# A change to a kernel

A Trainium2 kernel in raw Bass. Each change is traced through the code before it is run; then its result is given, and at the end why.

## The inputs

From the reference program:

~~~python
D_MODEL = 1024
BATCH = 1
SEQ = 128
DEPTH = 2
DEC_BATCH = 1
DEC_SEQ = 128
PAST_LEN = 128
GRID_W = 64
ROPE_THETA = 10000.0
NORM_EPS = 1e-6
Q_BLOCK = 128
RET_HEADS = 4
RET_QK_DIM = 64
RET_V_DIM = 64
RET_CHUNK = 128
DIFF_HEADS = 4
DIFF_QK_DIM = 32
DIFF_V_DIM = 2 * DIFF_QK_DIM
MLA_HEADS = 8
MLA_Q_LORA = 256
MLA_KV_LORA = 128
MLA_NOPE_DIM = 64
MLA_ROPE_DIM = 32
MLA_V_DIM = 64
RET_QK_W = RET_HEADS * RET_QK_DIM
RET_V_W = RET_HEADS * RET_V_DIM
DIFF_QK_W = DIFF_HEADS * 2 * DIFF_QK_DIM
DIFF_V_W = DIFF_HEADS * DIFF_V_DIM
MLA_V_W = MLA_HEADS * MLA_V_DIM
MIX_W = RET_V_W + DIFF_V_W + MLA_V_W
IN_SPLITS = (RET_QK_W, RET_QK_W, RET_V_W, RET_V_W, DIFF_QK_W, DIFF_QK_W, DIFF_V_W, MLA_Q_LORA, MLA_KV_LORA, MLA_ROPE_DIM)
IN_W = sum(IN_SPLITS)
N_EXPERTS = 64
TOP_K = 6
N_GROUPS = 8
TOPK_GROUPS = 4
EXPERT_FF = 256
SHARED_FF = 256
ROUTED_SCALE = 2.5
EXPERT_BLOCK = 128
kernel_name = 'hybrid_ret_diff_mla_moe_dit_step'
~~~

The reference program's inputs, by name, type and shape:

~~~text
x_prompt: float32 [1, 128, 1024]
x_sample: float32 [1, 128, 1024]
cache_diff_k: float32 [1, 2, 4, 128, 64]
cache_diff_v: float32 [1, 2, 4, 128, 64]
cache_mla_ckv: float32 [1, 2, 128, 128]
cache_mla_kpe: float32 [1, 2, 128, 32]
state_ret_fwd: float32 [1, 2, 4, 64, 64]
state_ret_bwd: float32 [1, 2, 4, 64, 64]
c: float32 [1, 1024]
c_ctx: float32 [1024]
w_ada: float32 [2, 1024, 6144]
b_ada: float32 [2, 6144]
norm_mix: float32 [2, 1024]
norm_ffn: float32 [2, 1024]
norm_final: float32 [1024]
w_in: float32 [2, 1024, 2208]
ret_decay_fwd: float32 [2, 4]
ret_decay_bwd: float32 [2, 4]
diff_lambda: float32 [2, 4, 32]
diff_subln: float32 [2, 64]
mla_q_norm: float32 [2, 256]
mla_w_uq: float32 [2, 256, 768]
mla_kv_norm: float32 [2, 128]
mla_w_ukv: float32 [2, 128, 1024]
w_out: float32 [2, 1024, 1024]
router_w: float32 [2, 1024, 64]
router_bias: float32 [2, 64]
exp_w_gate: float32 [2, 64, 1024, 256]
exp_w_up: float32 [2, 64, 1024, 256]
exp_w_down: float32 [2, 64, 256, 1024]
sh_w_gate: float32 [2, 1024, 256]
sh_w_up: float32 [2, 1024, 256]
sh_w_down: float32 [2, 256, 1024]
~~~

## The kernel

This version passes the check below. Parts that the changes do not touch are left out, as marked.

~~~python
import math
from contextlib import ExitStack
import numpy as np
import concourse.bass as bass
from concourse import mybir
F32 = mybir.dt.float32
BF16 = mybir.dt.bfloat16
I32 = mybir.dt.int32
U32 = mybir.dt.uint32
ALU = mybir.AluOpType
ACT = mybir.ActivationFunctionType
AX = mybir.AxisListType
P = 128
D = 1024
NC_ = D // P
G = 2
T = G * P
DEPTH = 2
EPS = 1e-6
GRID_W = 64
ROPE_THETA = 10000.0
RET_H, RET_D = 4, 64
DIF_H, DIF_D, DIF_V = 4, 32, 64
MLA_H, MLA_N, MLA_R, MLA_V = 8, 64, 32, 64
MLA_QK = MLA_N + MLA_R
Q_LORA, KV_LORA = 256, 128
IN_W = 2208
E = 64
GROUPS = 8
TOP_G, TOP_K = 4, 6
FF = 256
ROUTED_SCALE = 2.5
FIXED = 4
TURNS = 10
QUAD_CAP, PAIR_CAP = 32, 64
ROUNDS = 2 + 2 * TURNS
PER_TURN = 6
UP_TURN, DOWN_TURN = 1, 2
ARENA = 18816
TAKEN, NEVER = 3.0e38, -3.0e38
def quad_at(m):
    return FIXED + PER_TURN * m
def pair_at(m):
    return FIXED + PER_TURN * m + 4
CONSTS = ["ident", "ones", "cols", "rot_d", "cos_d", "sin_d", "fwd", "bwd", "before", "iota",
          "order"]
EARLY = 3
SMALL_W = G * NC_ + DEPTH * 6 * NC_ + 4 * NC_
EARLY_W = EARLY * P + SMALL_W
CO = {n: P * i + (SMALL_W if i >= EARLY else 0) for i, n in enumerate(CONSTS)}
COL = {"i+1": 0, "C-i": 1, "C-1-i": 2, "i": 3, "eps": 4, "sel": 5, "first": 13, "sum": 14, "cap": 16}
FIRST_W = len(CONSTS) * P + SMALL_W
ROWS_TO = 4 * 512 + DEPTH * (64 + 64 + KV_LORA + Q_LORA + 128 + 8)
LATE_W = ROWS_TO + P + 2 * MLA_R
def angles(dim):
    i = np.arange(P)
    freqs = ROPE_THETA ** (-np.arange(0, dim // 2, 2, dtype=np.float32) / (dim // 2))
    ar = (i // GRID_W)[:, None] * freqs[None, :].astype(np.float32)
    ac = (i % GRID_W)[:, None] * freqs[None, :].astype(np.float32)
    return np.concatenate([ar, ar, ac, ac], axis=-1).astype(np.float32)
def latent_tables():
    ang = angles(MLA_R)
    sign = np.repeat(np.array([-1.0, 1.0, -1.0, 1.0], np.float32), MLA_R // 4)
    cos, sin = np.cos(ang), np.sin(ang) * sign
    rows = np.zeros((P, P), np.float32)
    rows[MLA_N:MLA_QK], rows[MLA_QK:] = cos.T, sin.T
    return np.concatenate([rows, cos, sin], axis=1)
def shape_constants():
    AT = {n: k for k, n in enumerate(CONSTS)}
# ... lines 70 to 108 left out
ADA_AT = [{"P3": [4, 5], "P4": [6], "UQ": [7], "M": [8, 9], "P0a": [10], "P0b": [11], "P1a": [12, 13], "P1b": [14, 15]},
          {"P3": [17], "P4": [18], "UQ": [19], "M": [20], "P0a": [21], "P0b": [22], "P1b": [23]}]
ADA_NORM = {2: 16}
ADA_BY = [4, 6]
THIRD = 2048
LOADED_EARLY = [(("w_in", 0, 2), ("chunks", 0, 2)), (("w_in", 0, 3), ("chunks", 0, 2)), (("mla", 0, 0), ("ada", 0, 6)),
# ... lines 115 to 117 left out
    def ada(l, *places):
        out.extend(("ada", n // 12, n % 12) for at in places for n in ADA_AT[l].get(at, []))
# ... lines 120 to 139 left out
def load_order(used):
    out = list(used)
    for piece, ahead_of in LOADED_EARLY:
        out.remove(piece)
        out.insert(out.index(ahead_of), piece)
    return out
def trunk(nc, t, out):
    ctx = ExitStack()
    with ctx:
        def sb(name, shape, dt=F32):
            return ctx.enter_context(nc.sbuf_tensor(name, shape, dt))
        def sem(name):
            return ctx.enter_context(nc.semaphore(name))
        RING = 4
# ... lines 154 to 158 left out
        xn, hT = xh[:, 0], xh[:, 1]
# ... lines 160 to 182 left out
        small = sb("small", [P, 512])
# ... lines 184 to 187 left out
        def carve(n, name=None):
            at[0] += n
            assert at[0] <= ARENA, at[0]
            return arena[:, at[0] - n:at[0]]
        def split(ap, *sizes):
            o, parts = 0, []
            for n in sizes:
                parts.append(ap[:, o:o + n])
                o += n
            return parts
# ... lines 198 to 220 left out
        shift_sum = arena[:, G * NC_ * E:G * NC_ * E + G * E]
# ... lines 222 to 275 left out
        PS = ctx.enter_context(nc.psum_tensor("PS", [P, 8, 512], F32))
        def C(name, w=P, parts=P):
            return cst[0:parts, CO[name]:CO[name] + w]
        def col(name, w=1):
            o = CO["cols"] + COL[name]
            return cst[:, o:o + w]
        ident = C("ident")
        def r_bias(l):
            return rows[:, l, 0:64]
        def r_subln(l):
            return rows[:, l, 64:128]
        def r_kvn(l):
            return rows[:, l, 128:128 + KV_LORA]
        def r_qn(l):
            return rows[:, l, 256:256 + Q_LORA]
        def r_lam(l):
            return rows[:, l, 512:640]
        def r_dec(l):
            return rows[:, l, 640:648]
        def bc(ap, axis, n):
            u = ap.unsqueeze(axis)
            s = list(u.shape)
            s[axis] = n
            return u.to_broadcast(s)
        names = """const_in x_in small_in gain_in router_in router_done weights_used store_done
            gate_done up_done down_done sh_down order_ready sh_dn_in fixed_dn_in last_fixed_in
            quad_gate_in quad_up_in quad_dn_in pair_gate_in pair_up_in pair_dn_in
            cond_ready caches_placed
            tables_in chunk_r chunk_sel chunk_amp ada_r ada_sel ada_mod
            sq_ready sq_summed ss_ready std_ready rstd_ready rstd_spread xn_ready h_a h_d amp_ready
            proj qk_ready rv_ready dq_ready dk_ready cq_raw latent_std cqn_ready ckvn_ready
            decay_args decay_exps
# ... lines 308 to 317 left out
        S = {n: sem(n) for n in names}
# ... lines 319 to 347 left out
        UQ, UKV = 2 * MLA_H * P, MLA_H * (MLA_N + MLA_V)
        def w_ada_view(it):
            _, l, q = it
            third, quarter = divmod(q, 4)
            return t["w_ada"][l].rearrange("(p c) n -> p c n", c=NC_)[:, 2 * quarter:2 * quarter + 2,
                                                                      third * THIRD:(third + 1) * THIRD]
# ... lines 354 to 356 left out
        def ada_here(step, l, *places):
            for at in places:
                for n in ADA_AT[l].get(at, []):
                    step(n)
        PIECE_AT = {2: 1, 3: 2, 0: 3, 1: 4}
        def projected(eng, l, k, part):
            if part == 0:
                eng.wait_ge(S["proj"], 4 * l + PIECE_AT[k])
            else:
                eng.wait_ge(S["weights_used"], number[("w_in", l, k)] + 1)
        STEPS = (((0, 1), (2, 3), (4, 5), (6,), (7,)), ((0, 1), (2, 3), (4, 5), (6, 7)))
        def steps_of(k):
            return STEPS[(k + 1) % 2]
        def x_steps(k):
            return sum(len(steps_of(i)) for i in range(1, k + 1))
        SECOND_D = 3
        def h_d_count(k, c):
            return (k // 2) * (NC_ + SECOND_D) + (k % 2) * NC_ + (min(c + 1, SECOND_D) if k % 2 else c + 1)
        def k_bank(h):
            return 1 + h % 3
        def value_bank(l, g):
            return (2 if l == 0 else 4) + g
        def v_bank(k):
            return (5, 4, 6)[k]
        def wo_bank(c):
            return (0, 0, 1, 1, 3, 3, 6, 7)[c]
        UNITS = 6
        NEG_MAX, SUM, MAX, INV_SUM = range(4)
        def maps_of(i):
            return 8 if i % 3 == 0 else 4
        def unit_bank(i):
            return 2 * (i % 2)
        def unit_scale(i):
            return (DIF_D if i < 3 else MLA_QK) ** -0.5
        def map_at(i, j):
            w = 8 * P // maps_of(i)
            return PS[:, unit_bank(i) + j % 2, j // 2 * w:j // 2 * w + w]
        def unit_small(i, what):
            o = 340 + 16 * what + 8 * (i % 2)
            return small[:, o:o + maps_of(i)]
        def chain(eng, own):
            count = [0]
            def link(ins):
                count[0] += 1
                ins.then_inc(own, 1)
                eng.wait_ge(own, count[0])
            told = {}
            def settle(name):
                told[name] = told.get(name, 0) + 1
                eng.wait_ge(S[name], told[name])
            return link, settle
        def over_flag(eng, l):
            eng.wait_ge(S["flag_ready"], l + 1)
            return eng.value_load(flag_i[0:1, l:l + 1], min_val=0, max_val=1)
        BEFORE = 1
        OW = 2
        GATHERED, UPPED, TURNED, DOWNED, PE_STEPS = BEFORE + 1, BEFORE + 3, BEFORE + 4, BEFORE + 5, 6
        def expert_in(sp, l, at):
            return sp.value_load(order_i[0:1, l, at], min_val=0, max_val=E - 1)
# ... lines 416 to 433 left out
        def _(sp):
            def gate_or_up(l, x, half):
                return t[f"exp_w_{('gate', 'up')[half]}"][l, bass.ds(x, 1)].rearrange("e (p c) n -> (e p) (c n)", c=NC_)
            def down(l, x):
                return t["exp_w_down"][l, bass.ds(x, 1)].rearrange("e (p j) n -> (e p) (j n)", j=2)
            def gu_block(j, l, half):
                if j == RING:
                    return (fifth_gate, fifth_up)[half]
                if j == RING - 1 and half == 1:
                    return fourth_up
                return gu[:, expert_slot[l][j], half * NC_ * FF:(half + 1) * NC_ * FF]
            def dn_block(j):
                return (dn[:, j] if j < RING - 1 else (fourth_dn, fifth_dn)[j - RING + 1]).rearrange("p j n -> p (j n)")
            def load_fixed(j, l):
                slot = expert_slot[l][j]
                for half in range(2):
                    sp.dma_start(gu_block(j, l, half), gate_or_up(l, j, half)).then_inc(gu_loaded[slot], 16)
            def load_fixed_dn(j, l):
                sp.dma_start(dn_block(j if j < RING - 1 else RING), down(l, j)).then_inc(S["fixed_dn_in"], 16)
            def load_quad(j, l, x, part):
                if part == 2:
                    sp.dma_start(dn_block(j), down(l, x)).then_inc(S["quad_dn_in"], 16)
                else:
                    sp.dma_start(gu_block(j, l, part), gate_or_up(l, x, part)
                                 ).then_inc(S["quad_up_in" if part else "quad_gate_in"], 16)
            def load_pair(j, l, x, part):
                if part == 2:
                    sp.dma_start(dn_block(j), down(l, x)).then_inc(S["pair_dn_in"], 16)
                else:
                    sp.dma_start(gu_block(j, l, part), gate_or_up(l, x, part)
                                 ).then_inc(S["pair_up_in" if part else "pair_gate_in"], 16)
            sp.dma_start(xT[:, :, :].rearrange("p c t -> p (c t)"), t["packed_x"]).then_inc(S["x_in"], 16)
            sp.dma_start(cst[:, 0:EARLY_W], t["packed_first"][:, 0:EARLY_W]).then_inc(S["const_in"], 16)
            for l in range(DEPTH):
# ... lines 468 to 547 left out
                load_pair(RING, l, xf, 2)
                def turn_loads(m, at, last=False):
                    xl = expert_in(sp, l, at(pair_at(0) + 1))
                    xs = [expert_in(sp, l, at(quad_at(1) + j)) for j in range(4)]
# ... lines 552 to 570 left out
                with sp.Fori(0, TURNS - 2) as m:
                    turn_loads(m, lambda x: bass.ds(m * PER_TURN + x, 1))
                m = TURNS - 2
                xf = turn_loads(m, lambda x: slice(m * PER_TURN + x, m * PER_TURN + x + 1), last=True)
                xl = expert_in(sp, l, slice(pair_at(TURNS - 1) + 1, pair_at(TURNS - 1) + 2))
                for part in range(3):
# ... lines 577 to 600 left out
        def _(act):
            link, settle = chain(act, S["act_own"])
            A = nc.scalar.activation
# ... lines 604 to 607 left out
            def ada(n):
                if n % 4 < 3:
                    return
                act.wait_ge(S["weights_used"], number[items_ada[n]] + 1)
                if n // 4 == 1:
                    act.wait_ge(S["chunk_sel"], 4)
                else:
                    act.wait_ge(S["ada_sel"], n // 4 - 1)
                A(rada[:, :], PS[:, 7, :], ACT.Copy).then_inc(S["ada_r"], 1)
                settle("ada_r")
            def norm(k):
                if k % 2:
                    A(small[:, 500:501], col("eps"), ACT.Sqrt)
                for b, cs in enumerate(steps_of(k)):
                    if k == 0:
                        act.wait_ge(S["x_in"], 16)
                    else:
                        act.wait_ge(S["x_bank"], x_steps(k - 1) + b + 1)
                    A(hT[:, cs[0]:cs[-1] + 1, :], xT[:, cs[0]:cs[-1] + 1, :], ACT.Square).then_inc(S["sq_ready"], len(cs))
                act.wait_ge(S["ss_ready"], k + 1)
                sums = (small[:, 0:G], PS[:, 5, 0:2 * G:2]) if k % 2 else (small[:, 0:T], PS[:, 5, 0:T])
                A(*sums, ACT.Sqrt, bias=col("eps"), scale=1.0 / D).then_inc(S["std_ready"], 1)
                if k in ADA_NORM:
                    ada(ADA_NORM[k])
                l, w = divmod(k, 2)
                if k > 0:
                    act.wait_ge(S["amp_ready"], k)
                if k % 2:
                    A(small[:, 501:502], col("eps"), ACT.Sigmoid)
                for c in range(NC_):
                    if k == 0 and c % 2 == 0:
                        act.wait_ge(S["weights_used"], number[("chunks", 0, c // 2)] + 1)
                        if c > 0:
                            act.wait_ge(S["chunk_sel"], c // 2)
                        A(rada[:, :], PS[:, 7, :], ACT.Copy).then_inc(S["chunk_r"], 1)
                        act.wait_ge(S["chunk_amp"], c // 2 + 1)
                    act.wait_ge(S["xn_ready"], NC_ * k + c + 1)
                    for g in range(2 if k % 2 and c >= SECOND_D else 1):
                        ins = A(hT[:, c, g * P:g * P + P], xn[:, c, g * P:g * P + P], ACT.Identity, scale=amp[:, w, c, g:g + 1],
                                bias=mod[:, l, 3 * w, c, g:g + 1])
                    ins.then_inc(S["h_a"], 1)
                    if k % 2 and c == SECOND_D - 1:
                        act.wait_ge(S["logits_ready"], l + 1)
                        A(score, score, ACT.Sigmoid).then_inc(S["sig_exp"], 1)
            for l in range(DEPTH):
                U0 = UNITS * l
                def exps(i):
                    act.wait_ge(S["nb_ready"], U0 + i + 1)
                    w = 8 * P // maps_of(i)
                    for j in range(maps_of(i)):
                        ins = A(prob[:, i % 2, j * w:j * w + w], map_at(i, j), ACT.Exp,
                                bias=unit_small(i, NEG_MAX)[:, j:j + 1], scale=unit_scale(i),
                                accum_out=unit_small(i, SUM)[:, j:j + 1])
                    ins.then_inc(S["exp_done"], 1)
                def turned_maps(i):
                    act.wait_ge(S["dt_turned"], 3 * l + i + 1)
                    A(probT[:, i % 2, 0:4], PS[:, unit_bank(i), :].rearrange("p (t q) -> p t q", t=4),
                      ACT.Copy).then_inc(S["dt_out"], 1)
                def odd_half(i):
                    act.wait_ge(S["pt_turned"], 2 * (3 * l + i - 2))
                    A(probT[:, i % 2, 4:8], PS[:, unit_bank(i) + 1, :].rearrange("p (t q) -> p t q", t=4),
                      ACT.Copy).then_inc(S["pt_odd"], 1)
                def store(dst, src):
                    act.dma_start(dst, src).then_inc(S["store_done"], 16)
                    stores.append(dst)
# ... lines 673 to 680 left out
                def values_and_latent(g):
                    projected(act, l, 3, g)
                    bank = value_bank(l, g)
                    link(A(squares, PS[:, bank, 256:512], ACT.Square, accum_out=small[:, 304 + g:305 + g]))
                    A(dv_tok[:, g], PS[:, bank, 0:256], ACT.Copy)
                    A(cqn[:, g], PS[:, bank, 256:512], ACT.Copy).then_inc(S["cq_raw"], 1)
# ... lines 687 to 716 left out
                def queries(b):
                    act.wait_ge(S["uq"], 4 * l + b + 1)
                    A(qmT[:, 2 * b:2 * b + 2, :], PS[:, 5 - b % 2, :].rearrange("p (h t) -> p h t", h=2),
                      ACT.Copy).then_inc(S["qm_ready"], 1)
# ... lines 721 to 764 left out
                def value_and_gate(g):
                    projected(act, l, 1, g)
                    A(v_tok[:, g], PS[:, 5 - g, 0:256], ACT.Copy)
                    A(rgate[:, g], PS[:, 5 - g, 256:512], ACT.Silu).then_inc(S["rv_ready"], 1)
# ... lines 769 to 794 left out
                def results(n):
                    half = slice(64 * n, 64 * n + 64)
                    return A(yy[:, :, half], PS[:, 7 - n, :].rearrange("p (t c) -> p c t", c=NC_), ACT.Copy)
# ... lines 798 to 803 left out
                A(shs, PS[:, 6, :].rearrange("p (j t) -> p j t", j=2), ACT.Silu).then_inc(S["sh_silu"], 1)
                def hidden_and_results(m, u, last=False):
                    act.wait_ge(S["up_done"], m * 2 + (r0 + u + 1))
                    A(sact, PS[:, 5, 0:FF], ACT.Silu).then_inc(S["silu_ready"], 1)
                    if not last:
                        act.wait_ge(S["gathered"], m * 4 + (2 * (g0 + u + 1) + 1))
                        A(xg[:, 0:4], PS[:, 4, :].rearrange("p (c t) -> p c t", c=4), ACT.Copy).then_inc(S["xg_a"], 1)
                    for n in range(2):
                        act.wait_ge(S["down_a" if n == 0 else "down_done"], m * 2 + (r0 + u + 1))
                        results(n).then_inc(S["y_out"], 1)
# ... lines 814 to 825 left out
                              ).then_inc(o["xg"], 1)
                            act.wait_ge(o["pe"], e * (PE_STEPS * OW) + (PE_STEPS * w + UPPED))
                            A(sact, PS[:, 5, 0:FF], ACT.Silu).then_inc(o["silu"], 1)
                            for n in range(2):
                                act.wait_ge(o["pe"], e * (PE_STEPS * OW) + (PE_STEPS * w + DOWNED + n))
                                results(n).then_inc(o["y"], 1)
                hidden_and_results(TURNS - 1, 3, last=True)
            A(small[:, 500:501], col("eps"), ACT.Sqrt)
            for b in range(4):
                half, g = divmod(b, 2)
                act.wait_ge(S["turned_y"], b + 1)
                A(hT[:, 2 * b:2 * b + 2, :].rearrange("p c t -> p (c t)"), PS[:, 4 + 2 * g + half, :], ACT.Square,
                  accum_out=small[:, 2 * g + half:2 * g + half + 1]).then_inc(S["sq_ready"], 1)
            act.wait_ge(S["y_ms"], 1)
            A(small[:, 6:8], small[:, 4:6], ACT.Sqrt, bias=col("eps"), scale=1.0 / D).then_inc(S["std_ready"], 1)
            act.wait_ge(S["rstd_ready"], DEPTH + 1)
            act.wait_ge(S["y_gained"], 1)
            A(y_tok[:, 0], y_gained, ACT.Copy, scale=small[:, 6:7]).then_inc(S["y_prompt"], 1)
            settle("y_prompt")
            act.dma_start(out["y_prompt"][0], y_tok[:, 0]).then_inc(S["store_done"], 16)
            act.wait_ge(S["store_done"], 16 * (stores_in_layer * DEPTH + 2))
        @block.vector
        def _(v):
            link, settle = chain(v, S["dve_own"])
            tt, ts, stt = v.tensor_tensor, v.tensor_scalar, v.scalar_tensor_tensor
            v.wait_ge(S["x_in"], 16)
            v.wait_ge(S["const_in"], 16)
            def ada(third):
                la, q = divmod(third, 3)
                v.wait_ge(S["ada_sel"], third)
                tt(mod[:, la, 2 * q:2 * q + 2], PS[:, 6, 0:32].rearrange("p (s c g) -> p s c g", s=2, g=G),
                   bc(b_ada[:, la, 2 * q:2 * q + 2], 3, G), ALU.add).then_inc(S["ada_mod"], 1)
                v.wait_ge(S["ada_mod"], third + 1)
            def ada_lag(l, *places):
                for at in places:
                    for n in ADA_AT[l].get(at, []):
                        if n % 4 == 0 and n not in ada_flushed:
                            ada(n // 4 - 1)
            def amplify(k):
                l, w = divmod(k, 2)
                v.wait_ge(S["ada_mod"], (1, 4, 4, 6)[k])
                if k >= 2:
                    v.wait_ge(S["h_a"], NC_ * (k - 1))
                stt(amp[:, w], mod[:, l, 3 * w + 1], 1.0, bc(gains[:, 2 * w + l], 2, G), ALU.add,
                    ALU.mult).then_inc(S["amp_ready"], 1)
                settle("amp_ready")
            def norm(k):
                v.wait_ge(S["std_ready"], k + 1)
                l, w = divmod(k, 2)
                if k % 2:
                    v.reciprocal(small[:, G:2 * G], small[:, 0:G]).then_inc(S["rstd_ready"], 1)
                    link(v.tensor_copy(shift_sum, PS[:, 2, 0:G * E]))
                    v.wait_ge(S["rstd_spread"], l + 1)
                    factors = PS[:, 5, T:2 * T]
                else:
                    link(v.reciprocal(small[:, 0:T], small[:, 0:T]))
                    factors = small[:, 0:T]
                def normed(c):
                    tt(xn[:, c], xT[:, c], factors, ALU.mult).then_inc(S["xn_ready"], 1)
                def modulated(c):
                    v.wait_ge(S["xn_ready"], NC_ * k + c + 1)
                    ts(hT[:, c, P:T], xn[:, c, P:T], amp[:, w, c, 1:2], mod[:, l, 3 * w, c, 1:2], ALU.mult,
                       ALU.add).then_inc(S["h_d"], 1)
                if k % 2:
                    normed(0)
                    for c in range(SECOND_D):
                        normed(c + 1)
                        modulated(c)
                    v.wait_ge(S["router_done"], l + 1)
                    for g in range(G):
                        ins = stt(score[:, g], PS[:, 4, g * E:g * E + E], small[:, G + g:G + g + 1],
                                  shift_sum[:, g * E:g * E + E], ALU.mult, ALU.add)
                    ins.then_inc(S["logits_ready"], 1)
                    for c in range(SECOND_D + 1, NC_):
                        normed(c)
                    return
                if k == 0:
                    for c in range(NC_):
                        normed(c)
                else:
                    normed(0)
                for c in range(NC_):
                    if k == 0 and c % 2 == 0:
                        v.wait_ge(S["chunk_sel"], c // 2 + 1)
                        ins = tt(mod[:, 0, 0:2, c:c + 2], PS[:, 6, 0:8].rearrange("p (s c g) -> p s c g", s=2, g=G),
                                 bc(b_ada[:, 0, 0:2, c:c + 2], 3, G), ALU.add)
                        if c < NC_ - 2:
                            link(ins)
                        else:
                            ins.then_inc(S["ada_mod"], 1)
                            v.wait_ge(S["ada_mod"], 1)
                        stt(amp[:, 0, c:c + 2], mod[:, 0, 1, c:c + 2], 1.0, bc(gains[:, 0, c:c + 2], 2, G), ALU.add,
                            ALU.mult).then_inc(S["chunk_amp"], 1)
                        settle("chunk_amp")
                    if k > 0 and c + 1 < NC_:
                        normed(c + 1)
                    modulated(c)
            def lam_init_of(l):
                return 0.8 - 0.6 * math.exp(-0.3 * l)
            for l in range(DEPTH):
                lam_init = lam_init_of(l)
                U0 = UNITS * l
                def negated_max(i):
                    v.wait_ge(S["s_ready"], U0 + i + 1)
                    n = maps_of(i)
                    at = unit_bank(i)
                    link(v.tensor_reduce(unit_small(i, MAX).rearrange("p (s b) -> p b s", b=2),
                                         PS[:, at:at + 2, :].rearrange("p b (s k) -> p b s k", s=n // 2), AX.X, ALU.max))
                    ts(unit_small(i, NEG_MAX), unit_small(i, MAX), -unit_scale(i), None, ALU.mult
                       ).then_inc(S["nb_ready"], 1)
                    settle("nb_ready")
                def even_half(i):
                    v.wait_ge(S["pt_turned"], 2 * (3 * l + i - 3) + 1)
                    v.tensor_copy(probT[:, i % 2, 0:4], PS[:, unit_bank(i), :].rearrange("p (t q) -> p t q", t=4)
                                  ).then_inc(S["pt_even"], 1)
                    settle("pt_even")
                def scaled(i):
                    n = maps_of(i)
                    v.wait_ge(S["exp_done"], U0 + i + 1)
                    link(v.reciprocal(unit_small(i, INV_SUM), unit_small(i, SUM)))
                    maps = prob[:, i % 2].rearrange("p (j k) -> p j k", j=n)
                    tt(maps, maps, bc(unit_small(i, INV_SUM), 2, 8 * P // n), ALU.mult).then_inc(S["p_scaled"], 1)
                    settle("p_scaled")
                def latent_results(i):
                    v.wait_ge(S["pv_done"], U0 + i + 1)
                    n = maps_of(i) // 2
                    at, tokens = (2 if i == 5 else 0), (slice(0, P) if i == 3 else slice(P, T))
                    v.tensor_copy(latent_T[:, at:at + n, tokens], PS[:, unit_bank(i), 0:P * n].rearrange("p (k t) -> p k t", k=n)
                                  ).then_inc(S["o_done"], 1)
                    settle("o_done")
                def combined(i):
                    n = maps_of(i)
                    w = 8 * P // n
                    v.wait_ge(S["exp_done"], U0 + i + 1)
                    sums, inv, factor = unit_small(i, SUM), unit_small(i, INV_SUM), unit_small(i, MAX)[:, 0:n // 2]
                    link(v.reciprocal(inv, sums))
                    link(tt(factor, sums[:, 0:n:2], inv[:, 1:n:2], ALU.mult))
                    link(ts(factor, factor, nlam[:, l:l + 1], None, ALU.mult))
                    maps = prob[:, i % 2].rearrange("p (j k) -> p j k", j=n)
# ... lines 965 to 1130 left out
                link(tt(shift_rt[:, 1], router, bc(mod[:, l, 3, :, 1], 2, E), ALU.mult))
                v.tensor_reduce(shift_sum.rearrange("p (g e) -> p g e", g=G), shift_rt.rearrange("p g c e -> p g e c"), AX.X,
                                ALU.add).then_inc(S["router_scaled"], 1)
                v.wait_ge(S["store_done"], 16 * stores_in_layer * (l + 1))
                v.wait_ge(S["ada_mod"], ADA_BY[l])
                def add_squares(cs, last=False):
                    v.wait_ge(S["sq_ready"], NC_ * (2 * l + 1) + cs[-1] + 1)
                    for c in cs:
                        if c > 0:
                            ins = tt(hT[:, 0], hT[:, 0], hT[:, c], ALU.add)
                            if last:
                                ins.then_inc(S["sq_summed"], 1)
                            else:
                                link(ins)
# ... lines 1145 to 1167 left out
                def take_top(src, k, dst):
                    for g in range(G):
                        last = v.max(top8[:, g], src[:, g])
                    link(last)
                    link(v.memset(top8[:, :, k:8], NEVER))
                    for g in range(G):
                        last = v.match_replace(dst[:, g], top8[:, g], src[:, g], TAKEN)
                    link(last)
# ... lines 1176 to 1196 left out
                def iota_of(n):
                    return bc(bc(cst[:, CO["iota"]:CO["iota"] + P // n], 1, n), 1, G)
                def columns(x, n, at):
                    return bc(x.rearrange("p e g -> p (e g)")[:, at].rearrange("p (e g) -> p g e", g=G), 3, P // n)
                def fixed_columns(x, n, at):
                    return bc(x[:, :, at:at + n], 3, P // n)
                def one_hot(b, n, at, fixed=False):
                    return tt(onehot[b].rearrange("p g (e s) -> p g e s", e=n), iota_of(n),
                              fixed_columns(posu, n, at) if fixed else columns(pos, n, at), ALU.is_equal)
                def gate_it(b, n, at, fixed=False):
                    return tt(gated.rearrange("p g (e s) -> p g e s", e=n),
                              onehot[b].rearrange("p g (e s) -> p g e s", e=n),
                              fixed_columns(score, n, at) if fixed else columns(wgt, n, at), ALU.mult)
# ... lines 1210 to 1232 left out
                def these(n, at):
                    return slice(G * at, G * (at + n))
                def turned_out():
                    return v.tensor_copy(turned_back, PS[:, 6, :])
                def hidden_and_choice(m, u, gate_next, choose_after, shared=False):
                    b = u % 2
                    v.wait_ge(S["silu_ready"], m * 2 + (r0 + u + 1))
# ... lines 1240 to 1245 left out
                    turned_out().then_inc(S["turn_out"], 1)
                    if gate_next is not None:
                        v.wait_ge(S["sel_ready"], m * 2 + (s0_ + u + 2))
                        gate_it(1 - b, *gate_next).then_inc(S["gated_ready"], 1)
                    if choose_after is not None:
                        one_hot(b, *choose_after).then_inc(S["sel_ready"], 1)
                    if gate_next is not None:
                        v.wait_ge(S["gathered"], m * 4 + (2 * (g0 + u + 1) + 2))
                        v.tensor_copy(xg[:, 4:8], PS[:, 4, :].rearrange("p (c t) -> p c t", c=4)).then_inc(S["xg_b"], 1)
# ... lines 1255 to 1294 left out
                                  mod[:, l, 5, c, g:g + 1], xT[:, c, tk], ALU.mult, ALU.add)
                    if c % 2:
                        ins.then_inc(S["x_bank"], 1)
                        settle("x_bank")
            def by_token(g):
                return PS[:, 4 + 2 * g:6 + 2 * g, :].rearrange("p b n -> p (b n)").rearrange("p (c t) -> p t c", c=NC_)
            gain = final_gain.rearrange("p (t c) -> p t c", c=NC_)
            v.wait_ge(S["gain_in"], 16)
            v.wait_ge(S["turned_y"], 4)
            v.wait_ge(S["sq_ready"], 2 * DEPTH * NC_ + 3)
            tt(y_gained.rearrange("p (t c) -> p t c", c=NC_), by_token(0), gain, ALU.mult).then_inc(S["y_gained"], 1)
            v.wait_ge(S["sq_ready"], 2 * DEPTH * NC_ + 4)
            tt(small[:, 4:6], small[:, 0:4:2], small[:, 1:4:2], ALU.add).then_inc(S["y_ms"], 1)
            v.wait_ge(S["std_ready"], 2 * DEPTH + 1)
            v.reciprocal(small[:, 6:8], small[:, 6:8]).then_inc(S["rstd_ready"], 1)
            v.wait_ge(S["rstd_ready"], DEPTH + 1)
            stt(y_tok[:, 1].rearrange("p (t c) -> p t c", c=NC_), by_token(1), small[:, 7:8], gain, ALU.mult,
                ALU.mult).then_inc(S["y_sample"], 1)
        @block.tensor
        def _(pe):
            mmul = pe.matmul
            def turn(dst, src, parts=P):
                return pe.transpose(dst, src, ident[0:parts, 0:parts])
            pe.wait_ge(S["const_in"], 16)
            def piece(it):
                pe.wait_ge(gu_loaded[item_slot[it]], loaded_at[it])
                return gu[:, item_slot[it], :]
            def ada_select(third):
                pe.wait_ge(S["ada_r"], third)
                pe.wait_ge(S["ada_mod"], third)
                for c in range(4):
                    ins = mmul(PS[:, 6, 0:32].rearrange("p (j c g) -> p c j g", j=4, c=4)[:, c], rada[:, c * P:c * P + P],
                               col("sel", 8), start=True, stop=True)
                ins.then_inc(S["ada_sel"], 1)
            def ada(n, flush=False):
                w = piece(items_ada[n])
                third, quarter = divmod(n, 4)
                if quarter == 0:
                    if third == 1:
                        pe.wait_ge(S["chunk_r"], NC_ // 2)
                    else:
                        pe.wait_ge(S["ada_r"], third - 1)
                wv = w.rearrange("p (c n) -> p c n", c=2)
                for c in range(2):
                    for j in range(4):
                        ins = mmul(PS[32 * j:32 * j + 32, 7, :], condw[:, 2 * quarter + c, :], wv[:, c, 512 * j:512 * j + 512],
                                   start=(quarter == 0 and c == 0), stop=(quarter == 3 and c == 1))
                ins.then_inc(S["weights_used"], 1)
                if quarter == 0 and n not in ada_flushed:
                    ada_select(third - 1)
                if flush:
                    ada_select(third)
            def fill(n, bank=7):
                for _ in range(n):
                    mmul(PS[:, bank, :], ident, cst[:, 0:512], start=True, stop=True)
            def norm(k):
                if k % 2 == 0:
                    for c in range(NC_):
                        if any(c == cs[0] for cs in steps_of(k)):
                            pe.wait_ge(S["sq_ready"], NC_ * k + [cs[-1] for cs in steps_of(k) if c == cs[0]][0] + 1)
                        ins = mmul(PS[:, 5, 0:T], C("ones"), hT[:, c], start=(c == 0), stop=(c == NC_ - 1))
                    ins.then_inc(S["ss_ready"], 1)
                    if k in ADA_NORM:
                        ada(ADA_NORM[k])
                    return
                l = k // 2
                def routed(cs):
                    for c in cs:
                        pe.wait_ge(S["x_bank"], x_steps(2 * l) + [c in step for step in STEPS[0]].index(True) + 1)
                        for g in range(G):
                            ins = mmul(PS[:, 4, g * E:g * E + E], xT[:, c, g * P:g * P + P], scaled_rt[:, g, c],
                                       start=(c == 0 and g == 0), stop=(c == NC_ - 1), skip_group_check=True)
                    return ins
                pe.wait_ge(S["x_bank"], x_steps(2 * l) + 1)
                pe.wait_ge(S["router_scaled"], l + 1)
                mmul(PS[:, 2, 0:G * E], C("ones"), shift_sum, start=True, stop=True)
                routed(range(4))
                pe.wait_ge(S["sq_summed"], l + 1)
                for g in range(G):
                    ins = mmul(PS[:, 5, 2 * g:2 * g + 2], hT[:, 0, g * P:g * P + P], C("ones", 2), start=True, stop=True)
                ins.then_inc(S["ss_ready"], 1)
                routed(range(4, 6))
                pe.wait_ge(S["rstd_ready"], l + 1)
                for g in range(G):
                    ins = mmul(PS[:, 5, T + g * P:T + g * P + P], small[:, G + g:G + g + 1].to_broadcast([P, P]), ident,
                               start=True, stop=True)
                ins.then_inc(S["rstd_spread"], 1)
                routed(range(6, NC_)).then_inc(S["router_done"], 1)
            def project(bank, o, lhs, rhs, fresh=None):
                for k in range(NC_):
                    if fresh is not None:
                        pe.wait_ge(S["h_a"], NC_ * fresh + k + 1)
                        pe.wait_ge(S["h_d"], h_d_count(fresh, k))
                    ins = mmul(PS[0:lhs(k).shape[-1], bank, o:o + rhs(k).shape[-1]], lhs(k), rhs(k), start=(k == 0),
                               stop=(k == NC_ - 1))
                return ins
            for l in range(DEPTH):
                norm(2 * l)
                def tok(g):
                    return lambda k: hT[:, k, g * P:g * P + P]
                def wcol(w, a, n, width=512):
                    wv = w[:, 0:NC_ * width].rearrange("p (c n) -> p c n", c=NC_)
                    return lambda k: wv[:, k, a:a + n]
                def all_tok(k):
                    return hT[:, k, :]
                U0 = UNITS * l
                def differential_scores(i, half):
# ... lines 1402 to 1414 left out
                def latent_scores(i):
                    pe.wait_ge(S["o_done"], U0 + i - 1)
                    tokens = slice(0, P) if i == 3 else slice(P, T)
                    ks = slice(0, 1) if i == 3 else slice(1, 3)
                    parts = MLA_QK if i == 3 else P
                    if i > 3:
                        pe.wait_ge(S["q_roped"], 2 * l + i - 3)
                    for j in range(maps_of(i)):
                        h = j + (4 if i == 5 else 0)
                        ins = mmul(map_at(i, j), qmT[0:parts, h, tokens],
                                   kmT[0:parts, h, ks].rearrange("p k t -> p (k t)"), start=True, stop=True)
                    ins.then_inc(S["s_ready"], 1)
# ... lines 1427 to 1464 left out
                if l == 0:
                    pe.wait_ge(S["cond_ready"], 1)
                    def chunks(i):
                        w = piece(("chunks", 0, i)).rearrange("p (c n) -> p c n", c=NC_)
                        if i > 0:
                            pe.wait_ge(S["chunk_r"], i)
                        for k in range(NC_):
                            j = k % 4
                            ins = mmul(PS[32 * j:32 * j + 32, 7, :], condw[:, k, :], w[:, k], start=(k < 4), stop=(k >= 4))
                        ins.then_inc(S["weights_used"], 1)
                    def chunks_select(i):
                        pe.wait_ge(S["chunk_r"], i + 1)
                        if i > 0:
                            pe.wait_ge(S["chunk_amp"], i)
                        for n in range(4):
                            ins = mmul(PS[:, 6, 2 * n:2 * n + 2], rada[:, n * P:n * P + P], col("sum", 2), start=True, stop=True)
                        ins.then_inc(S["chunk_sel"], 1)
                    def fresh(k):
                        pe.wait_ge(S["h_a"], k + 1)
                        pe.wait_ge(S["h_d"], k + 1)
                    def queries_and_keys(ks, told=False):
                        w = piece(("w_in", 0, 2))
                        for b in range(2) if told else (None,):
                            for k in ks:
                                fresh(k)
                                for o in range(4) if b is None else (2 * b, 2 * b + 1):
                                    ins = mmul(PS[:, 4 + o // 2, (o % 2) * T:(o % 2) * T + T], wcol(w, 128 * o, 128)(k), all_tok(k),
                                               start=(k == 0 and o % 2 == 0), stop=(k == NC_ - 1), skip_group_check=True)
                            if told:
                                ins.then_inc(S["weights_used"] if b else S["proj"], 1)
                    def values_and_latent(ks, told=False):
                        w = piece(("w_in", 0, 3))
                        for both in (((0,), (1,)) if told else ((0, 1),)):
                            for k in ks:
                                fresh(k)
                                for g in both:
                                    ins = mmul(PS[:, value_bank(0, g), :], tok(g)(k), wcol(w, 0, 512)(k), start=(k == 0),
                                               stop=(k == NC_ - 1))
                            if told:
                                ins.then_inc(S["weights_used"] if 1 in both else S["proj"], 1)
# ... lines 1505 to 1582 left out
                def queries(b):
                    if b == 0:
                        pe.wait_ge(S["cqT_ready"], l + 1)
                    elif b == 1:
                        pe.wait_ge(S["ckvT_ready"], l + 1)
                    else:
                        pe.wait_ge(S["qm_ready"], 4 * l + b - 1)
                    for h in (2 * b, 2 * b + 1):
                        for k in range(2):
                            ins = mmul(PS[:, 5 - b % 2, (h % 2) * T:(h % 2) * T + T],
                                       w_uq[:, k, P * h:P * h + P], cqT[:, k], start=(k == 0), stop=(k == 1))
                    ins.then_inc(S["uq"], 1)
# ... lines 1595 to 1665 left out
                def turn_mix(b, bank):
                    for k in (2 * b, 2 * b + 1):
                        for g in range(G):
                            ins = turn(PS[:, bank, ((k % 2) * 2 + g) * P:((k % 2) * 2 + g + 1) * P],
                                       mix[:, g, k * P:k * P + P])
                    ins.then_inc(S["t_mix"], 1)
# ... lines 1672 to 1680 left out
                def project_out(c, ks, first, last):
                    for k in ks:
                        ins = mmul(PS[:, wo_bank(c), (c % 2) * T:(c % 2) * T + T], wo[k // 4][:, k % 4, c],
                                   mixT[:, k] if k < 4 else latent_T[:, k - 4],
                                   start=(first and k == ks[0] and c in (0, 2, 4, 6, 7)), stop=(last and k == ks[-1]),
                                   skip_group_check=True)
                        if c == NC_ - 1 and k == 7:
                            ins.then_inc(S["weights_used"], 1)
                    return ins
# ... lines 1690 to 1692 left out
                pe.wait_ge(S["mixT_a"], l + 1)
                project_out(0, others, True, False)
                project_out(1, others, True, False)
                ada_select(ADA_BY[l] - 1)
                project_out(2, others, True, False)
                for c in range(2):
                    turn(PS[:, 2, c * P:c * P + P], kT[:, c, 0:P])
                for c in range(2):
                    ins = turn(PS[:, 2, (2 + c) * P:(3 + c) * P], dkT[:, c, 0])
                ins.then_inc(S["t_k"], 1)
                project_out(3, others, True, False)
                pe.wait_ge(S["ktok_ready"], l + 1)
                for d in range(2):
# ... lines 1706 to 1710 left out
                turn_mix(0, 5)
                project_out(4, others, True, False)
                pe.wait_ge(S["mixT_d"], l + 1)
                for c in range(NC_):
                    if c < 5:
                        ins = project_out(c, theirs, False, True)
                    else:
                        if c == 6:
# ... lines 1719 to 1726 left out
                def shared_part(bank, u, j, ks, first=None):
                    for k in ks:
                        ins = mmul(PS[:, bank, j * T:j * T + T], w[:, u, k, j], hT[:, k, :],
                                   start=(k == 0 if first is None else first), stop=(k == NC_ - 1), skip_group_check=True)
                    return ins
                for c in range(NC_):
# ... lines 1733 to 1764 left out
                def gather(b, half):
                    for c in range(4 * half, 4 * half + 4):
                        for g in range(G):
                            ins = mmul(PS[:, 4, (c % 4) * P:(c % 4) * P + P], h_tok[:, g, c], onehot[b][:, g],
                                       start=(g == 0), stop=(g == 1))
                    return ins
                def scatter(told=None, first=False, cs=range(NC_)):
                    for c in cs:
                        ins = mmul(PS[:, c // 2, (c % 2) * T:(c % 2) * T + T], yy[:, c], selT,
                                   start=(first and c % 2 == 0), stop=False, skip_group_check=True)
                        if told is not None and c % 2:
                            ins.then_inc(told, 1)
                    return ins
                def turn_pair(gated):
                    for j in range(2):
                        turn(PS[:, 6, j * P:j * P + P], hh.rearrange("p (t j) -> p j t", j=2)[:, j])
                    for g in range(G):
                        ins = turn(PS[:, 6, (2 + g) * P:(3 + g) * P], gated[:, g])
                    return ins
# ... lines 1784 to 1793 left out
                def shared_up():
                    for j in range(2):
                        ins = shared_part(7, 1, j, range(NC_))
                    ins.then_inc(S["weights_used"], 1)
                def shared_down():
                    pe.wait_ge(S["sh_dn_in"], 16 * (l + 1))
                    pe.wait_ge(S["sh_h"], l + 1)
                    wd = dn[:, RING - 1].rearrange("p j (c t) -> p j c t", c=NC_)
                    for c in range(NC_):
                        for j in range(2):
                            ins = mmul(PS[:, c // 2, (c % 2) * T:(c % 2) * T + T], wd[:, j, c], shh[:, j], start=False,
                                       stop=False, skip_group_check=True)
                    ins.then_inc(S["sh_down"], 1)
                def block_of(x):
                    return x.rearrange("p (k n) -> p k n", k=NC_)
                def gate_up(j):
                    whole = gu[:, expert_slot[l][j], :]
                    return block_of(whole[:, 0:NC_ * FF]), block_of(whole[:, NC_ * FF:2 * NC_ * FF])
                def expert_round(m, u, gus, dns, gates_in, ups_in, downs_in, last=False, between=None):
                    b, w = u % 2, P // len(gus)
                    pe.wait_ge(S["xg_b"], m * 2 + (g0 + u + 1))
# ... lines 1815 to 1862 left out
                def quad(m):
                    expert_round(m, 2, quad_gus, quad_dns, [(S["quad_gate_in"], m * 64 + 64 * t0)],
                                 [(S["quad_up_in"], m * 64 + 64 * t0)], (S["quad_dn_in"], m * 64 + 64 * t0))
                def pair(m, last=False, between=None):
                    expert_round(m, 3, ((block_of(fifth_gate), block_of(fifth_up)), own[0]), (fifth_dn, dn[:, 0]),
                                 [(S["pair_gate_in"], m * 32 + 32 * t0)], [(S["pair_up_in"], m * 32 + 32 * t0)],
                                 (S["pair_dn_in"], m * 32 + 32 * t0), last=last, between=between)
# ... lines 1870 to 1917 left out
_OUTS = [("y_prompt", (1, P, D)), ("y_sample", (1, P, D)), ("diff_k", (1, DEPTH, DIF_H, P, 2 * DIF_D)),
# ... lines 1919 to 1921 left out
PACKED = ("x_prompt", "x_sample", "c_ctx", "c", "b_ada", "norm_mix", "norm_ffn", "cache_diff_k", "cache_diff_v",
# ... lines 1923 to 1925 left out
    def by_partition(a):
        a = a.reshape(-1, P, NC_)
        return a.transpose(1, 0, 2).reshape(P, -1)
# ... lines 1929 to 1955 left out
def kernel(**inputs):
# ... lines 1957 to 1960 left out
    for name, value in laid_out(inputs).items():
        a = np.ascontiguousarray(value)
        arrays[f"in_{name}"] = a
        t[name] = nc.dram_tensor(f"in_{name}", a.shape, mybir.dt.from_np(a.dtype), kind="ExternalInput").ap()
    for name, shape in _OUTS:
        out[name] = nc.dram_tensor(f"out_{name}", shape, F32, kind="ExternalOutput").ap()
# ... lines 1967 to 1970 left out
~~~

## The check

Each version is built for the chip and then run in the instruction-level simulator with its race detector on. The run must end, and the outputs must be finite and agree with the reference within bounds. A version can fail by a data race, a semaphore race, a deadlock, NaN or inf, wrong values, a read of memory that it has not written, or a refusal by the build. The simulator fills memory that was never written with NaN and refuses most reads of bytes that still belong to an earlier tile.

## Change 1, to the kernel above

~~~diff
--- before.py
+++ after.py
@@ -625,7 +625,7 @@
                         act.wait_ge(S["x_bank"], x_steps(k - 1) + b + 1)
                     A(hT[:, cs[0]:cs[-1] + 1, :], xT[:, cs[0]:cs[-1] + 1, :], ACT.Square).then_inc(S["sq_ready"], len(cs))
                 act.wait_ge(S["ss_ready"], k + 1)
-                sums = (small[:, 0:G], PS[:, 5, 0:2 * G:2]) if k % 2 else (small[:, 0:T], PS[:, 5, 0:T])
+                sums = (small[:, 0:G], PS[:, 5, 0:2 * G:2]) if k > 0 else (small[:, 0:T], PS[:, 5, 0:T])
                 A(*sums, ACT.Sqrt, bias=col("eps"), scale=1.0 / D).then_inc(S["std_ready"], 1)
                 if k in ADA_NORM:
                     ada(ADA_NORM[k])
@@ -838,7 +838,7 @@
                   accum_out=small[:, 2 * g + half:2 * g + half + 1]).then_inc(S["sq_ready"], 1)
             act.wait_ge(S["y_ms"], 1)
             A(small[:, 6:8], small[:, 4:6], ACT.Sqrt, bias=col("eps"), scale=1.0 / D).then_inc(S["std_ready"], 1)
-            act.wait_ge(S["rstd_ready"], DEPTH + 1)
+            act.wait_ge(S["rstd_ready"], 2 * DEPTH)
             act.wait_ge(S["y_gained"], 1)
             A(y_tok[:, 0], y_gained, ACT.Copy, scale=small[:, 6:7]).then_inc(S["y_prompt"], 1)
             settle("y_prompt")
@@ -872,10 +872,11 @@
             def norm(k):
                 v.wait_ge(S["std_ready"], k + 1)
                 l, w = divmod(k, 2)
-                if k % 2:
+                if k > 0:
                     v.reciprocal(small[:, G:2 * G], small[:, 0:G]).then_inc(S["rstd_ready"], 1)
-                    link(v.tensor_copy(shift_sum, PS[:, 2, 0:G * E]))
-                    v.wait_ge(S["rstd_spread"], l + 1)
+                    if k % 2:
+                        link(v.tensor_copy(shift_sum, PS[:, 2, 0:G * E]))
+                    v.wait_ge(S["rstd_spread"], k)
                     factors = PS[:, 5, T:2 * T]
                 else:
                     link(v.reciprocal(small[:, 0:T], small[:, 0:T]))
@@ -1307,7 +1308,7 @@
             tt(small[:, 4:6], small[:, 0:4:2], small[:, 1:4:2], ALU.add).then_inc(S["y_ms"], 1)
             v.wait_ge(S["std_ready"], 2 * DEPTH + 1)
             v.reciprocal(small[:, 6:8], small[:, 6:8]).then_inc(S["rstd_ready"], 1)
-            v.wait_ge(S["rstd_ready"], DEPTH + 1)
+            v.wait_ge(S["rstd_ready"], 2 * DEPTH)
             stt(y_tok[:, 1].rearrange("p (t c) -> p t c", c=NC_), by_token(1), small[:, 7:8], gain, ALU.mult,
                 ALU.mult).then_inc(S["y_sample"], 1)
         @block.tensor
@@ -1326,7 +1327,7 @@
                     ins = mmul(PS[:, 6, 0:32].rearrange("p (j c g) -> p c j g", j=4, c=4)[:, c], rada[:, c * P:c * P + P],
                                col("sel", 8), start=True, stop=True)
                 ins.then_inc(S["ada_sel"], 1)
-            def ada(n, flush=False):
+            def ada(n, flush=False, between=None):
                 w = piece(items_ada[n])
                 third, quarter = divmod(n, 4)
                 if quarter == 0:
@@ -1339,6 +1340,8 @@
                     for j in range(4):
                         ins = mmul(PS[32 * j:32 * j + 32, 7, :], condw[:, 2 * quarter + c, :], wv[:, c, 512 * j:512 * j + 512],
                                    start=(quarter == 0 and c == 0), stop=(quarter == 3 and c == 1))
+                    if c == 0 and between is not None:
+                        between()
                 ins.then_inc(S["weights_used"], 1)
                 if quarter == 0 and n not in ada_flushed:
                     ada_select(third - 1)
@@ -1347,15 +1350,26 @@
             def fill(n, bank=7):
                 for _ in range(n):
                     mmul(PS[:, bank, :], ident, cst[:, 0:512], start=True, stop=True)
+            def spread(k):
+                pe.wait_ge(S["rstd_ready"], k)
+                for g in range(G):
+                    ins = mmul(PS[:, 5, T + g * P:T + g * P + P], small[:, G + g:G + g + 1].to_broadcast([P, P]), ident,
+                               start=True, stop=True)
+                ins.then_inc(S["rstd_spread"], 1)
             def norm(k):
                 if k % 2 == 0:
                     for c in range(NC_):
                         if any(c == cs[0] for cs in steps_of(k)):
                             pe.wait_ge(S["sq_ready"], NC_ * k + [cs[-1] for cs in steps_of(k) if c == cs[0]][0] + 1)
-                        ins = mmul(PS[:, 5, 0:T], C("ones"), hT[:, c], start=(c == 0), stop=(c == NC_ - 1))
+                        if k == 0:
+                            ins = mmul(PS[:, 5, 0:T], C("ones"), hT[:, c], start=(c == 0), stop=(c == NC_ - 1))
+                        else:
+                            for g in range(G):
+                                ins = mmul(PS[:, 5, 2 * g:2 * g + 2], hT[:, c, g * P:g * P + P], C("ones", 2),
+                                           start=(c == 0 and g == 0), stop=(c == NC_ - 1), skip_group_check=True)
                     ins.then_inc(S["ss_ready"], 1)
-                    if k in ADA_NORM:
-                        ada(ADA_NORM[k])
+                    if k > 0:
+                        ada(ADA_NORM[k], between=lambda: spread(k))
                     return
                 l = k // 2
                 def routed(cs):
@@ -1374,11 +1388,7 @@
                     ins = mmul(PS[:, 5, 2 * g:2 * g + 2], hT[:, 0, g * P:g * P + P], C("ones", 2), start=True, stop=True)
                 ins.then_inc(S["ss_ready"], 1)
                 routed(range(4, 6))
-                pe.wait_ge(S["rstd_ready"], l + 1)
-                for g in range(G):
-                    ins = mmul(PS[:, 5, T + g * P:T + g * P + P], small[:, G + g:G + g + 1].to_broadcast([P, P]), ident,
-                               start=True, stop=True)
-                ins.then_inc(S["rstd_spread"], 1)
+                spread(k)
                 routed(range(6, NC_)).then_inc(S["router_done"], 1)
             def project(bank, o, lhs, rhs, fresh=None):
                 for k in range(NC_):
~~~

### Trace

1. The diff, in order.
   - ACT `norm`: for k=2 the Sqrt reads `PS[:,5,0:4:2]` and writes `small[:,0:2]`, where it used 256 columns.
   - ACT tail: the `rstd_ready` wait goes from 3 to 4.
   - DVE `norm`: k=2 takes the reciprocal into `small[:,2:4]`, waits `rstd_spread` >= k, and reads `PS[:,5,256:512]`. The `shift_sum` copy stays odd-only.
   - DVE tail: the `rstd_ready` wait becomes 4.
   - PE `ada`: gains a `between` callback after c=0.
   - PE `spread(k)`: new, writes bank 5 columns 256:512 and increments `rstd_spread`.
   - PE `norm`: k=2 sums into four columns of bank 5, then runs `ada(16, between=spread(2))`. The odd norms call `spread(k)`.

2. Do the counts agree everywhere? DEPTH is 2, so k runs 0 to 3. `rstd_ready` is incremented by DVE in k=1, 2, 3 and in the tail, giving 1, 2, 3, 4. `spread(k)` waits for k: 1, 2, 3. Both tails wait for 2*DEPTH = 4, reached only by the tail reciprocal. `rstd_spread` rises to 1, 2, 3 and DVE waits for 1, 2, 3. The old `l + 1` would have let k=3 through at 2, but both sides now use k. Each has one incrementing engine in the printed lines. Counts close.

3. Is the narrow sum right? For k=2, c=0, g=0: `start=True` into columns 0:2 clears the written bits of bank 5 on all four quadrants. c=0, g=1 has `start=False` into columns 2:4; those bits are clear, so it overwrites. c=1..7 accumulate in both. The Trainium skill's PSUM page allows exactly this: first flag only on the first matmul in the bank, groups in disjoint columns. Each output is `hT[:,c,tokens].T @ ones`: tokens on partitions, two equal columns per group. Columns 0 and 2 hold the sums of squares for g=0 and g=1. ACT reads `0:4:2`, shape [128,2], into `small[:,0:2]`, with scale 1/D and eps on every partition. Correct and fully written. `ss_ready` rides on c=7, g=1, the last issued; matmuls complete in program order.

4. Is the spread right? lhsT is `small[:,2+g]` broadcast to [128,128], rhs is `ident`. Out[m,n] = sum over p of r[p]*ident[p,n] = r[n] on every partition. Columns 256:384 serve g=0, 384:512 serve g=1, matching `xT[:,c]` with 256 tokens. The `start=True` of g=1 clears bits but not the data of g=0, and nothing accumulates there later. The clear also covers columns 0:4, whose group is finished. DVE `tt` has one PSUM input and one SBUF input, which is legal.

5. Does the spread collide with ACT's read of bank 5? Sqrt increments `std_ready` to 3 on completion, DVE waits for 3, takes the reciprocal, and increments `rstd_ready` to 2, on which PE waits. Ordered. The first sum matmul enters bank 5 after `sq_ready`, as the wide version did, and the spread waits for a DVE reciprocal that comes later in DVE's stream than any layer-0 use DVE makes of that bank.

6. Does the callback break bank 7? `ada(16)` gives third 4, quarter 0. c=0 issues four matmuls with start, `between()` writes bank 5, and c=1 accumulates in bank 7. The clear covers one bank, so bank 7 keeps its bits. The `ins` inside `spread` is its own local; the outer `ins` is reassigned by c=1, so `weights_used` rises on the last bank 7 matmul.

7. Can PE, held inside `ada(16)`, be needed by DVE before its reciprocal? `amplify(2)` waits for `ada_mod` 4. That would be a cycle if third 3 were selected only after `ada(16)`. But PE runs `ada_select(ADA_BY[0] - 1)` = `ada_select(3)` in layer 0's output projection, and DVE waits for `ada_mod` >= 4 in layer 0 before `add_squares`. So `ada_mod` is 4 long before. Its other wait, `h_a` >= 8, was met by norm(0). `ada_flushed` is in left-out lines, but `ada_select` at the end of `ada(16)` stands after the spread anyway. DVE norm(2) needs `std_ready` 3, coming from `ss_ready` 3, incremented before `ada(16)`. ACT's `ada(16)` returns since 16 % 4 < 3. `ada_r` >= 3 comes from n = 7, 11, 15 in layer 0. No cycle.

8. New dependence: DVE's factors now wait for piece 16. PE already waited for that piece before any layer-1 projection. The SP stream lines are left out; nothing printed ties this load to norm(2)'s results.

9. Are `small[:,0:4]` safe? At k=2 ACT writes 0:2; the previous reader, DVE's k=1 reciprocal, precedes `ss_ready` 3 by the layer's chain. DVE writes 2:4 after its own k=1 score reads and after waiting on `rstd_spread` 1, which closed PE's reads. At k=2 PE's reads end before `rstd_spread` 2. The old `link(v.reciprocal)` goes, but DVE no longer reads that result from `small`; it waits for the PE result.

10. Is `hT` overwritten under the sums? New h values need `std_ready` 3, hence `ss_ready` 3, after all sixteen matmuls. Closed.

11. Bank 5 is now read by DVE through normed(7) in layer 1. Can PE write it meanwhile? The first projection streams with `fresh`, so its first matmul may start at `h_a` 17 and `h_d` (11+1) = 12, while DVE still reads factors for c >= 2. If that first block were in bank 5, it would be a collision. `project` has k inside one block: its k=7 step waits for `h_a` 24 and `h_d` 19, which lie after normed(7). Thus if layer 1 uses `project` block by block, only the bank of the first block matters and all later blocks, `value_bank(1,1)` = 5 included, are safe. Layer 1's calls (left out) do not show the first bank. The printed layer-0 order begins queries in bank 4, and PIECE_AT puts values, in banks 4 and 5, second. No printed line puts bank 5 first.

12. Do the odd norms change? PE does the same matmuls at the same place, with waits of 1 and 3 rather than 1 and 2. DVE order is unchanged.

13. Weighing: sums, broadcast, counts and the callback all close. The riskiest new access is DVE's read of `PS[:,5,256:512]` throughout norm(2). Its start is closed by `v.wait_ge(S["rstd_spread"], k)`, its end by the `fresh` waits in `project` for every block but the first, whose bank is unprinted. The forecast is a pass, with the residual risk a bank 5 race.

Verdict before the run: it passes the check (chance of passing: 82 in 100).

### Result

The version passed the check. It also gave the right result on a Trainium2 chip.

## Why change 1 passed

A near version failed with a data race:

~~~text
RaceCondition: Single-core race (core 0)
READ(small) without proper synchronization with prior op WRITE(small) which is DVE instruction #711, but this READ is only synchronized with DVE instructions through #710.
Prior Instruction I-3226 : DVE Reciprocal wait:S[std_ready]>=5 out=[dt.float32@small_set+6:[[512, 128], [1, 2]]] in=[dt.float32@small_set+6:[[512, 128], [1, 2]]]  update:S[rstd_ready]++1
[cut]
~~~

From that version to this one:

~~~diff
--- before.py
+++ after.py
@@ -1309,5 +1309,5 @@
             v.wait_ge(S["std_ready"], 2 * DEPTH + 1)
             v.reciprocal(small[:, 6:8], small[:, 6:8]).then_inc(S["rstd_ready"], 1)
-            v.wait_ge(S["rstd_ready"], DEPTH + 1)
+            v.wait_ge(S["rstd_ready"], 2 * DEPTH)
             stt(y_tok[:, 1].rearrange("p (t c) -> p t c", c=NC_), by_token(1), small[:, 7:8], gain, ALU.mult,
                 ALU.mult).then_inc(S["y_sample"], 1)
~~~

The easiest place to break is the tail of the vector block. `norm` now increments `rstd_ready` for k = 1, 2 and 3, where it used to do so only for k = 1 and 3. The count before the tail is therefore 3, and the tail's `v.reciprocal(small[:, 6:8], ...)` makes it 4. Only `v.wait_ge(S["rstd_ready"], 2 * DEPTH)` makes the final `stt` wait for that reciprocal before it reads `small[:, 7:8]` as its scalar.

The near version kept `DEPTH + 1` = 3 there, which `norm(3)` had already met. The message names the DVE Reciprocal with `std_ready>=5` and output at `small` +6, DVE instruction #711, and a read ordered only through #710. The reader's own line is cut; it is likely this `stt`, because only its wait differs. In the kernel before the change, 3 was itself the tail's count, so the same line protected it.

The rule that both sit on one engine and still need a wait comes from the message together with the diff, whose only changed line is the wait before this `stt`. The Trainium skill's VectorE page agrees: a [P,1] operand used straight after its writer is read stale on trn2. The near version on a chip: not run.

The other counts hold too: `spread(k)` waits for k, and `rstd_spread` reaches 1, 2, 3 as DVE expects.

The trace in hindsight. The forecast was right. Step 2 decided it: `rstd_ready` goes 1, 2, 3, 4 and both tails wait for 4, reached only by the tail reciprocal. The near version's message confirms that count. Step 13 ranked the read of `PS[:,5,256:512]` as riskiest; the near run broke at the tail wait instead, which step 2 had closed.



Step 11 rested on left-out layer-1 projection calls, step 8 on left-out SP loads, and step 7 partly on the unprinted `ada_flushed`. Step 9 covered only the printed users of `small`, and step 5 leaned on the older wide sum for entry into bank 5. The simulator run found no race or deadlock in these places, and the chip run gave the right result; neither shows which bank layer 1 fills first.

To carry over. When a change adds an increment to a semaphore inside a per-layer routine, recount every later absolute wait on it, on each engine, and check that the old threshold is not already met before the intended writer, even when reader and writer share the Vector engine.
